# A change to a kernel

A Trainium2 kernel in Tile. Each change is traced through the code before it is run; then its result is given, and at the end why.

## The inputs

From the reference program:

~~~python
D_MODEL = 1024
BATCH = 1
SEQ = 512
DEPTH = 2
HEAD_DIM = 64
N_HEADS_FOX = 8
N_HEADS_MOBA = 8
MIX_WIDTH = (N_HEADS_FOX + N_HEADS_MOBA) * HEAD_DIM
FOX_QKV_W = 3 * N_HEADS_FOX * HEAD_DIM
MOBA_QKV_W = 3 * N_HEADS_MOBA * HEAD_DIM
EVEN_IN_W = FOX_QKV_W + N_HEADS_FOX + MOBA_QKV_W + MIX_WIDTH
Q_BLOCK = 128
MOBA_BLOCK = 256
MOBA_TOPK = 3
ROPE_THETA = 500000.0
ROT_DIM = HEAD_DIM // 4
CONV_WIDTH = 31
CONV_CH = D_MODEL
NORM_EPS = 1e-6
LN_EPS = 1e-5
kernel_name = "fox_moba_conformer_hybrid"
_drawn_inputs = setup_inputs
def setup_inputs(seed: int = 0) -> dict:
    key = jax.random.key(seed)
    ks = jax.random.split(key, 16)
    f32 = jnp.float32
    nrm = lambda k, shape, s: jax.random.normal(k, shape, f32) * s
    return {
        "x": jax.random.normal(ks[0], (BATCH, SEQ, D_MODEL), f32),
        "l0_norm": 1.0 + nrm(ks[1], (D_MODEL,), 0.02),
        "l0_w_in": nrm(ks[2], (D_MODEL, EVEN_IN_W), D_MODEL ** -0.5),
        "l0_b_f": jnp.linspace(2.0, 7.0, N_HEADS_FOX, dtype=f32) + nrm(ks[3], (N_HEADS_FOX,), 0.1),
        "l0_qn_fox": 1.0 + nrm(ks[4], (HEAD_DIM,), 0.02),
        "l0_kn_fox": 1.0 + nrm(ks[5], (HEAD_DIM,), 0.02),
        "l0_qn_moba": 1.0 + nrm(ks[6], (HEAD_DIM,), 0.02),
        "l0_kn_moba": 1.0 + nrm(ks[7], (HEAD_DIM,), 0.02),
        "l0_w_out": nrm(ks[8], (MIX_WIDTH, D_MODEL), MIX_WIDTH ** -0.5),
        "l1_norm": 1.0 + nrm(ks[9], (D_MODEL,), 0.02),
        "l1_w_in": nrm(ks[10], (D_MODEL, 3 * CONV_CH), D_MODEL ** -0.5),
        "l1_conv_w": nrm(ks[11], (CONV_WIDTH, 1, CONV_CH), CONV_WIDTH ** -0.5),
        "l1_conv_b": nrm(ks[12], (CONV_CH,), 0.02),
        "l1_ln_g": 1.0 + nrm(ks[13], (CONV_CH,), 0.02),
        "l1_ln_b": nrm(ks[14], (CONV_CH,), 0.02),
        "l1_w_out": nrm(ks[15], (CONV_CH, D_MODEL), CONV_CH ** -0.5),
    }
def setup_inputs(seed=0):
    import zlib
    import numpy as np
    out = dict(_drawn_inputs(seed))
    spreads = {}
    factors = {'l0_norm': 8.0,
     'l0_qn_fox': 8.0,
     'l0_kn_fox': 8.0,
     'l0_qn_moba': 8.0,
     'l0_kn_moba': 8.0,
     'l1_norm': 23.429,
     'l1_conv_b': 24.31,
     'l1_ln_g': 47.5,
     'l1_ln_b': 49.117}
    for name, (base, spread) in spreads.items():
        noise = np.random.default_rng([zlib.crc32(name.encode()), seed]).standard_normal(out[name].shape)
        drawn = base * np.exp(spread * noise) if base else spread * noise
        out[name] = __import__('jax').numpy.asarray(drawn.astype(out[name].dtype))
    for name, factor in factors.items():
        out[name] = (out[name] * factor).astype(out[name].dtype)
    return out
~~~

## The kernel

This version passes the check below.

~~~python
from contextlib import ExitStack
import concourse.bass as bass
import concourse.tile as tile
from concourse import mybir
from concourse._compat import with_exitstack
from concourse.masks import make_identity
F32 = mybir.dt.float32
F32R = mybir.dt.float32r
BF = mybir.dt.bfloat16
I32 = mybir.dt.int32
AF = mybir.ActivationFunctionType
ALU = mybir.AluOpType
AX = mybir.AxisListType
P = 128
S = 512
NT = S // P
D = 1024
KC = D // P
HD = 64
NH = 8
WIN0 = 4104
CONV = 31
NORM_EPS = 1e-6
LN_EPS = 1e-5
BIG = 1e30
WC = 256
WPAD = 260
POOLT = [11] * 8
DMAS = range(22, 34)
APARTS = 2
TMB = 5
NU = 3
def SPLIT_ENG(i, nc):
    if i in DMAS:
        return None
    return nc.gpsimd if (2 <= i < 16 and i % 2 == 0) or i in (17, 18, 19) else nc.vector
PB = 4
PTB = 4
STK = 1
HP = None
HP1 = None
WPARTS = 1
BK = (3, 2, 2)
PACE = (0.5, 0.7, 0.7, 0.5)
@with_exitstack
def tile_kernel(ctx: ExitStack, tc: tile.TileContext, x, l0_norm, l0_w_in, l0_b_f, l0_qn_fox,
                l0_kn_fox, l0_qn_moba, l0_kn_moba, l0_w_out, l1_norm, l1_w_in, l1_conv_w,
                l1_conv_b, l1_ln_g, l1_ln_b, l1_w_out, rope_tab, out):
    nc = tc.nc
    V, A, G, T, SY = nc.vector, nc.scalar, nc.gpsimd, nc.tensor, nc.sync
    xr = x.rearrange("b s d -> (b s) d")
    outr = out.rearrange("b s d -> (b s) d")
    consts = ctx.enter_context(tc.tile_pool(name="consts", bufs=1))
    main = ctx.enter_context(tc.tile_pool(name="main", bufs=1))
    small = ctx.enter_context(tc.tile_pool(name="small", bufs=4))
    dram = ctx.enter_context(tc.tile_pool(name="dram", bufs=1, space=bass.MemoryType.DRAM))
    ps = ctx.enter_context(tc.tile_pool(name="ps", bufs=1, space=bass.MemoryType.PSUM))
    def bank(tag, bufs):
        return ps.tile([P, 512], F32, tag=tag, name=tag, bufs=bufs)
    def mmbank():
        return bank("mm", BK[0])
    def tpbank():
        return bank("tp", BK[1])
    def sbank():
        return bank("s", BK[2])
    def bc_row(src, n, parts=P):
        return bass.AP(tensor=src.tensor, offset=src.offset, ap=[[0, parts], [1, n]])
    l1p = []
    def flat(pool, dt, tag, n, bufs, wide=WPAD):
        x = pool.tile([P, KC * wide], dt, tag=tag, name=tag, bufs=bufs)
        return x[:, :KC * n].rearrange("p (k n) -> p k n", k=KC)
    def load_w(src, row, c0, n, parts):
        st = flat(main, F32, "wst", n, 2)
        m = KC // parts
        for k in range(0, KC, m):
            ap = bass.AP(tensor=src.tensor, offset=src.offset + c0 + k * P * row,
                         ap=[[row, P], [row * P, m], [1, n]])
            SY.dma_start(st[:, k:k + m, :], ap)
        return st, n
    def split_w(w, ring, eng, parts):
        st, n = w
        if ring == "main":
            hi, lo = flat(main, F32R, "whi", n, 2), flat(main, F32R, "wlo", n, 2)
        else:
            hi, lo = (flat(l1p[0], F32R, "wx", n, 4, WC) for _ in range(2))
        m = KC // parts
        for k in range(0, KC, m):
            ks = slice(k, k + m)
            A.activation(hi[:, ks], st[:, ks], AF.Copy)
            if eng is None:
                A.activation(lo[:, ks], st[:, ks], AF.Copy, scale=-1.0)
            else:
                eng.tensor_tensor(lo[:, ks], st[:, ks], hi[:, ks].bitcast(F32), op=ALU.subtract)
        if eng is None:
            G.dma_start(lo.bitcast(F32), st, accum_op=ALU.add)
        return hi, lo
    def big(name, dt=F32):
        return main.tile([P, KC, S], dt, tag="big", name=name, bufs=3)
    attn = tc.tile_pool(name="attn", bufs=1)
    at = attn.__enter__()
    grow0 = at.tile([1, D], F32, tag="pt", name="grow0", bufs=PTB)
    SY.dma_start(grow0, bc_row(l0_norm, D, 1))
    xt = []
    for t in range(NT):
        xt.append(at.tile([P, D], F32, tag="qk", name="xt", bufs=4))
    def fetch_x(t):
        SY.dma_start(xt[t], xr[t * P:(t + 1) * P, :])
    FQ, FK, FV, MQ, MK, MV, GT = 0, 512, 1024, 1544, 2056, 2568, 3080
    wsrc = [(l0_w_in, WIN0, c, n) for c, n in (
        (MQ, WC), (MK, WC), (MV, WC), (MQ + WC, WC), (MK + WC, WC), (MV + WC, WC),
        (FV + 260, 260), (FQ, WC), (FK, WC), (FV, 260), (FQ + WC, WC), (FK + WC, WC),
        (GT, WC), (GT + WC, WC), (GT + 2 * WC, WC), (GT + 3 * WC, WC))]
    wsrc += [(l0_w_out, D, c * WC, WC) for c in range(4)]
    for c in range(4):
        wsrc += [(l1_w_in, 3 * D, c * WC, WC), (l1_w_in, 3 * D, D + c * WC, WC)]
    wsrc += [(l1_w_in, 3 * D, 2 * D + c * WC, WC) for c in range(4)]
    wsrc += [(l1_w_out, D, c * WC, WC) for c in range(4)]
    rings = ["main"] * 16 + ["main", "main", "x", "x"] * 3 + ["main", "main", "x", "x"] + ["main"] * 4
    raw, wts = {}, {}
    def fetch(i):
        if i < len(wsrc):
            raw[i] = load_w(*wsrc[i], 4 if i == 0 else 1)
    def split(i):
        if i < len(wsrc):
            wts[i] = split_w(raw.pop(i), rings[i], SPLIT_ENG(i, nc), APARTS if i in DMAS else 4 if i == 0 or 17 <= i < 24 else WPARTS)
    fetch_x(0)
    fetch(0)
    fetch_x(1)
    fetch_x(2)
    fetch_x(3)
    fetch(1)
    identf = consts.tile([P, P], F32, name="identf")
    make_identity(nc, identf)
    identb = consts.tile([P, P], BF, name="identb")
    V.tensor_copy(identb, identf)
    jp = at.tile([P, S], I32, tag="p", name="jp", bufs=PB)
    G.iota(jp, pattern=[[1, S]], base=0, channel_multiplier=-1)
    maskb = consts.tile([P, P], BF, name="maskb")
    V.tensor_scalar(maskb, jp[:, :P], 0.0, BIG, op0=ALU.is_gt, op1=ALU.mult)
    tri = consts.tile([P, S], F32, name="tri")
    V.tensor_scalar(tri, jp, 0.0, None, op0=ALU.is_ge)
    mhalf = consts.tile([P, 32], F32, name="mhalf")
    V.memset(mhalf, -0.5)
    grows = at.tile([4, 2, HD], F32, tag="sq", name="grows", bufs=2)
    for i, g in enumerate((l0_qn_fox, l0_kn_fox, l0_qn_moba, l0_kn_moba)):
        SY.dma_start(grows[i:i + 1], bass.AP(tensor=g.tensor, offset=g.offset,
                                             ap=[[0, 1], [0, 2], [1, HD]]))
    gains = consts.tile([P, 4], F32, name="gains")
    pgn = bank("o", 1)
    T.transpose(pgn[:, :4], grows.rearrange("g h d -> g (h d)"), identf[:4, :4])
    V.tensor_copy(gains, pgn[:, :4])
    rope = consts.tile([P, 2, NT, 16], F32, name="rope")
    SY.dma_start(rope, rope_tab)
    grope = consts.tile([P, 2, 16], F32, name="grope")
    for i, g in enumerate((l0_qn_moba, l0_kn_moba)):
        SY.dma_start(grope[:, i, :], bc_row(g, 16))
    bfb = consts.tile([P, NH], F32, name="bfb")
    SY.dma_start(bfb, bc_row(l0_b_f, NH))
    ropeA, ropeB = [], []
    for i in range(2):
        a = consts.tile([P, NT, 16], F32, name=f"ropeA{i}")
        G.tensor_tensor(a, rope[:, 0], grope[:, i, None, :].to_broadcast([P, NT, 16]), op=ALU.mult)
        b = consts.tile([P, NT, 16], F32, name=f"ropeB{i}")
        for h in range(2):
            o, s = slice(8 * h, 8 * h + 8), slice(8 - 8 * h, 16 - 8 * h)
            G.tensor_tensor(b[:, :, o], rope[:, 1, :, o],
                            grope[:, i, None, s].to_broadcast([P, NT, 8]), op=ALU.mult)
        ropeA.append(a)
        ropeB.append(b)
    for h in range(2):
        for i in (2, 3):
            V.memset(gains[h * HD:h * HD + 16, i:i + 1], 1.0)
    gsc = consts.tile([P, 4], F32, name="gsc")
    for i in range(4):
        V.tensor_scalar(gsc[:, i:i + 1], gains[:, i:i + 1], -0.125 if i % 2 == 0 else 1.0, None,
                        op0=ALU.mult)
    def rms_scale(xin, junk):
        ss = small.tile([P, 1], F32, tag="ss", name="ss")
        A.activation(junk, xin, AF.Square, accum_out=ss)
        return rms_rstd(ss)
    def rms_rstd(ss):
        v = small.tile([P, 1], F32, tag="vv", name="vv")
        V.tensor_scalar(v, ss, 1.0 / D, NORM_EPS, op0=ALU.mult, op1=ALU.add)
        r = small.tile([P, 1], F32, tag="rr", name="rr")
        G.tensor_tensor(r, v, mhalf[:, :1], op=ALU.pow)
        return r
    def to_channels(src, dhi, dlo, t):
        for half in range(2):
            pt = tpbank()
            for j in range(4):
                k = half * 4 + j
                T.transpose(pt[:, j * P:(j + 1) * P], src[:, k * P:(k + 1) * P], identf)
            ptv = pt.rearrange("p (k t) -> p k t", k=4)
            oh = dhi[:, half * 4:half * 4 + 4, t * P:(t + 1) * P]
            ol = dlo[:, half * 4:half * 4 + 4, t * P:(t + 1) * P]
            A.activation(oh, ptv, AF.Copy)
            V.tensor_tensor(ol, ptv, oh.bitcast(F32), op=ALU.subtract)
    ones1 = consts.tile([1, P], F32, name="ones1")
    V.memset(ones1, 1.0)
    def gain_rows(row):
        pg = [sbank(), sbank()]
        for h in range(2):
            T.matmul(pg[h], ones1, row[:, h * 512:h * 512 + 512], start=True, stop=True)
        return pg
    def scaled(dst, xin, r, pg):
        for h in range(2):
            cs = slice(h * 512, h * 512 + 512)
            V.scalar_tensor_tensor(dst[:, cs], xin[:, cs], r, pg[h], op0=ALU.mult, op1=ALU.mult)
    hhi, hlo = big("hhi", F32R), big("hlo", F32R)
    pg0 = gain_rows(grow0)
    for t in range(NT):
        hn = at.tile([P, D], F32, tag="v", name="hn", bufs=2)
        r = rms_scale(xt[t], hn)
        scaled(hn, xt[t], r, pg0)
        to_channels(hn, hhi, hlo, t)
        if t == 0:
            split(0)
    def tok_mm(po, n, ahi, alo, t, w):
        whi, wlo = w
        ts = slice(t * P, (t + 1) * P)
        for k in range(KC):
            T.matmul(po, ahi[:, k, ts], whi[:, k, :n], start=k == 0, stop=False)
            T.matmul(po, ahi[:, k, ts], wlo[:, k, :n], start=False, stop=False)
            T.matmul(po, alo[:, k, ts], whi[:, k, :n], start=False, stop=k == KC - 1)
    def ch_mm(po, ahi, alo, w, ct, c0=0, n=S):
        whi, wlo = w
        cs = slice(ct * P, (ct + 1) * P)
        for k in range(KC):
            a, b = ahi[:, k, c0:c0 + n], alo[:, k, c0:c0 + n]
            T.matmul(po, whi[:, k, cs], a, start=k == 0, stop=False)
            T.matmul(po, whi[:, k, cs], b, start=False, stop=False)
            T.matmul(po, wlo[:, k, cs], a, start=False, stop=k == KC - 1)
    qk = {}
    vt = {}
    zf = consts.tile([P, NT, NH], F32, name="zf")
    def qk_chunk(i, key, rope_i=None):
        w = wts.pop(i)
        raw_t = at.tile([P, NT, WC], F32, tag="qk", name="qk", bufs=4)
        ss = small.tile([P, NT, 4], F32, tag="ssq", name="ssq")
        for t in range(NT):
            po = mmbank()
            tok_mm(po[:, :WC], WC, hhi, hlo, t, w)
            A.activation(raw_t[:, t, :], po[:, :WC], AF.Copy)
            sq = at.tile([P, WC], F32, tag="sq", name="sq", bufs=2)
            A.activation(sq, po[:, :WC], AF.Square)
            V.reduce_sum(ss[:, t, :], sq.rearrange("p (h d) -> p h d", h=4), axis=AX.X)
            if t < NT - 1:
                yield
        v = small.tile([P, NT, 4], F32, tag="vq", name="vq")
        V.tensor_scalar(v, ss, 1.0 / HD, NORM_EPS, op0=ALU.mult, op1=ALU.add)
        r = small.tile([P, NT, 4], F32, tag="rq", name="rq")
        G.tensor_tensor(r, v, mhalf[:, :16].rearrange("p (t h) -> p t h", t=NT), op=ALU.pow)
        r4 = raw_t.rearrange("p t (h d) -> p t h d", h=4)
        V.tensor_tensor(r4, r4, r[:, :, :, None].to_broadcast([P, NT, 4, HD]), op=ALU.mult)
        if rope_i is not None:
            ta = at.tile([P, NT, 4, 16], F32, tag="ta", name="ta", bufs=1)
            tb = at.tile([P, NT, 4, 16], F32, tag="tb", name="tb", bufs=1)
            bcA = ropeA[rope_i][:, :, None, :].to_broadcast([P, NT, 4, 16])
            G.tensor_tensor(ta, r4[:, :, :, 0:16], bcA, op=ALU.mult)
            for h in range(2):
                o, s = slice(8 * h, 8 * h + 8), slice(8 - 8 * h, 16 - 8 * h)
                G.tensor_tensor(tb[:, :, :, o], r4[:, :, :, s],
                                ropeB[rope_i][:, :, None, o].to_broadcast([P, NT, 4, 8]),
                                op=ALU.mult)
            G.tensor_tensor(r4[:, :, :, 0:16], ta, tb, op=ALU.add)
        qk[key] = raw_t
        yield
    def v_chunk(i, grp, c, n):
        w = wts.pop(i)
        if grp not in vt:
            vt[grp] = at.tile([P, NT, 512], F32, tag="v", name="v", bufs=2)
        for t in range(NT):
            po = mmbank()
            tok_mm(po[:, :n], n, hhi, hlo, t, w)
            c0 = 0 if c == 0 else (260 if n == 260 else WC)
            m = min(n, 512 - c0)
            A.activation(vt[grp][:, t, c0:c0 + m], po[:, :m], AF.Copy)
            if m < n:
                V.tensor_copy(zf[:, t, :], po[:, m:n])
            if t == NT - 1 and n > m:
                forget()
            yield
    cdram = dram.tile([NH, S], F32, name="cdram")
    def forget():
        z = consts.tile([P, NT, NH], F32, name="fz")
        V.tensor_tensor(z, zf, bfb[:, None, :].to_broadcast([P, NT, NH]), op=ALU.add)
        na = consts.tile([P, NT, NH], F32, name="fna")
        V.scalar_tensor_tensor(na, z, -1.0, z, op0=ALU.mult, op1=ALU.min)
        e = consts.tile([P, NT, NH], F32, name="fe")
        A.activation(e, na, AF.Exp)
        u = consts.tile([P, NT, NH], F32, name="fu")
        V.tensor_scalar(u, e, 1.0, None, op0=ALU.add)
        ln = consts.tile([P, NT, NH], F32, name="fln")
        A.activation(ln, u, AF.Ln)
        d = consts.tile([P, NT, NH], F32, name="fd")
        V.scalar_tensor_tensor(d, u, -1.0, e, op0=ALU.add, op1=ALU.subtract)
        ru = consts.tile([P, NT, NH], F32, name="fru")
        V.reciprocal(ru, u)
        V.tensor_tensor(d, d, ru, op=ALU.mult)
        V.tensor_tensor(d, d, ln, op=ALU.subtract)
        lf = consts.tile([P, NT, NH], F32, name="lf")
        V.scalar_tensor_tensor(lf, z, 0.0, d, op0=ALU.min, op1=ALU.add)
        pc = bank("o", 1)
        for t in range(NT):
            T.matmul(pc[:NH, t * P:S], lf[:, t, :], tri[:, :S - t * P], start=t == 0,
                     stop=t == NT - 1, skip_group_check=True)
        ct = at.tile([NH, S], F32, tag="cb", name="ct", bufs=2)
        V.tensor_copy(ct, pc[:NH, :])
        SY.dma_start(cdram, ct)
    ot = big("ot")
    ev = [0]
    last_exp = [None]
    def stacks(grp, pr, gi):
        q = qk[grp, "q", pr // 2]
        k = qk[grp, "k", pr // 2]
        cs = slice((pr % 2) * P, (pr % 2) * P + P)
        out_ = {}
        pq = tpbank()
        for t in range(NT):
            T.transpose(pq[:, t * P:(t + 1) * P], q[:, t, cs], identf)
        gq = gsc[:, gi:gi + 1]
        gk = gsc[:, gi + 1:gi + 2]
        halves = (slice(0, HD), slice(HD, P))
        for h in range(2):
            n, o = halves[h], halves[1 - h]
            s = at.tile([P, S], F32R, tag=f"qs{h}", name=f"qs{h}", bufs=2)
            A.activation(s[n], pq[n], AF.Copy, scale=gq[n])
            V.scalar_tensor_tensor(s[o], pq[n], gq[n], s[n].bitcast(F32), op0=ALU.mult,
                                   op1=ALU.subtract)
            out_["q", h] = s
        pk = tpbank()
        for t in range(NT):
            T.transpose(pk[:, t * P:(t + 1) * P], k[:, t, cs], identf)
        kl = at.tile([P, S], F32R, tag="kl", name="kl", bufs=2)
        for h in range(2):
            n, o = halves[h], halves[1 - h]
            s = at.tile([P, S], F32R, tag=f"ks{h}", name=f"ks{h}", bufs=2)
            A.activation(s[n], pk[n], AF.Copy, scale=gk[n])
            A.activation(s[o], pk[n], AF.Copy, scale=gk[n])
            V.scalar_tensor_tensor(kl[n], pk[n], gk[n], s[n].bitcast(F32), op0=ALU.mult,
                                   op1=ALU.subtract)
            out_["k", h] = s
        out_["kl"] = kl
        return out_
    def tile_of(grp, t, h, st, cb, pt):
        n = slice(h * HD, (h + 1) * HD)
        ts = slice(t * P, (t + 1) * P)
        w = (t + 1) * P
        wm = max(w, 256)
        po = sbank()
        T.matmul(po[:, :wm], st["q", h][:, ts], st["k", h][:, :wm], start=True, stop=False,
                 skip_group_check=True)
        T.matmul(po[:, :wm], st["q", h][n, ts], st["kl"][n, :wm], start=False, stop=False,
                 skip_group_check=True)
        T.matmul(po[:, ts], identb, maskb, start=False, stop=True, skip_group_check=True)
        p = at.tile([P, S], F32, tag="p", name="p", bufs=PB)
        nm = small.tile([P, 1], F32, tag="nm", name="nm")
        if cb is not None:
            V.tensor_tensor_reduce(p[:, :w], po[:, :w], cb[:, :w], 1.0, 3e38, ALU.add, ALU.min, nm)
            src = p[:, :w]
        else:
            V.tensor_reduce(nm, po[:, :w], axis=AX.X, op=ALU.min)
            src = po[:, :w]
        sm = small.tile([P, 1], F32, tag="sm", name="sm")
        last_exp[0] = A.activation(p[:, :w], src, AF.Exp, bias=nm, scale=-1.0, accum_out=sm)
        r = small.tile([P, 1], F32, tag="rs", name="rs")
        V.reciprocal(r, sm)
        V.tensor_scalar(p[:, :w], p[:, :w], r, None, op0=ALU.mult)
        tp = tpbank()
        for j in range(t + 1):
            T.transpose(tp[:, j * P:(j + 1) * P], p[:, j * P:(j + 1) * P], identf)
        dst = pt[:, 0:t + 1, ts]
        srcv = tp[:, :w].rearrange("p (k q) -> p k q", q=P)
        ev[0] += 1
        if ev[0] % 2:
            A.activation(dst, srcv, AF.Copy)
        else:
            V.tensor_copy(dst, srcv)
    pairs = [("moba", 0, 2, 4), ("moba", 1, 2, 5), ("moba", 2, 2, 6), ("moba", 3, 2, 7),
             ("fox", 0, 0, 0), ("fox", 1, 0, 1), ("fox", 2, 0, 2), ("fox", 3, 0, 3)]
    sts = {}
    def attention():
        for i, (grp, pr, gi, slot) in enumerate(pairs):
            if i not in sts:
                advance(need_qk[i])
                sts[i] = stacks(grp, pr, gi)
            st = sts.pop(i)
            pts, cbs = [], []
            for h in range(2):
                pts.append(at.tile([P, NT, S], F32, tag="pt", name="pt", bufs=PTB))
                cb = None
                if grp == "fox":
                    hd = 2 * pr + h
                    cb = at.tile([P, S], F32, tag="cb", name="cb", bufs=2)
                    SY.dma_start(cb, cdram[hd:hd + 1, :].to_broadcast([P, S]))
                cbs.append(cb)
            for t in range(NT):
                for h in range(2):
                    tile_of(grp, t, h, st, cbs[h], pts[h])
                    yield
                if t == STK and i + 1 < len(pairs):
                    advance(need_qk[i + 1])
                    g2, p2, i2, _ = pairs[i + 1]
                    with tc.high_priority(HP):
                        sts[i + 1] = stacks(g2, p2, i2)
            advance(need_v[i])
            po = bank("o", 1)
            for kt in range(NT):
                for h in range(2):
                    hd = 2 * pr + h
                    T.matmul(po[h * HD:(h + 1) * HD, kt * P:],
                             vt[grp][:, kt, hd * HD:(hd + 1) * HD], pts[h][:, kt, kt * P:],
                             start=kt == 0, stop=kt == NT - 1, skip_group_check=True)
            A.activation(ot[:, slot, :], po, AF.Copy)
    graw = {}
    def gate_chunk(i, c):
        w = wts.pop(i)
        graw[c] = at.tile([P, 2, S], F32, tag="qk", name="graw", bufs=4)
        for ct in range(2):
            po = mmbank()
            ch_mm(po, hhi, hlo, w, ct)
            V.tensor_copy(graw[c][:, ct, :], po)
            yield
    def step(i, f, *a):
        fetch(i + 2)
        split(i + 1)
        f(i, *a)
    def dense():
        for i, f, a in ((0, qk_chunk, (("moba", "q", 0), 0)), (1, qk_chunk, (("moba", "k", 0), 1)),
                        (2, v_chunk, ("moba", 0, WC)),
                        (3, qk_chunk, (("moba", "q", 1), 0)), (4, qk_chunk, (("moba", "k", 1), 1)),
                        (5, v_chunk, ("moba", 1, WC)),
                        (6, v_chunk, ("fox", 1, 260)), (7, qk_chunk, (("fox", "q", 0),)),
                        (8, qk_chunk, (("fox", "k", 0),)), (9, v_chunk, ("fox", 0, 260)),
                        (10, qk_chunk, (("fox", "q", 1),)), (11, qk_chunk, (("fox", "k", 1),)),
                        (12, gate_chunk, (0,)), (13, gate_chunk, (1,)), (14, gate_chunk, (2,)),
                        (15, gate_chunk, (3,))):
            fetch(i + 2)
            split(i + 1)
            yield from f(i, *a)
    need_qk = (8, 8, 20, 20, 36, 36, 48, 48)
    need_v = (12, 12, 24, 24, 40, 40, 40, 40)
    dn, done = dense(), 0
    def advance(n):
        nonlocal done
        while done < min(n, 64):
            next(dn, None)
            done += 1
    att = attention()
    total = 0.0
    for tl in range(64):
        with tc.high_priority(HP):
            next(att)
        total = max(total, done) + PACE[tl // 16]
        advance(int(total))
    with tc.high_priority(HP):
        next(att, None)
    advance(10 ** 6)
    mhi, mlo = big("mhi", F32R), big("mlo", F32R)
    for k in range(KC):
        g = graw[k // 2][:, k % 2, :]
        with tc.issue_after(last_exp[0].ins):
            A.activation(g, g, AF.Silu)
        V.tensor_tensor(ot[:, k, :], ot[:, k, :], g, op=ALU.mult)
        A.activation(mhi[:, k, :], ot[:, k, :], AF.Copy)
        V.tensor_tensor(mlo[:, k, :], ot[:, k, :], mhi[:, k, :].bitcast(F32), op=ALU.subtract)
    attn.__exit__(None, None, None)
    l1 = ctx.enter_context(tc.tile_pool(name="l1", bufs=1))
    l1p.append(l1)
    grow1 = l1.tile([P, D], F32, name="grow1")
    SY.dma_start(grow1, bc_row(l1_norm, D))
    x1 = l1.tile([P, NT, D], F32, name="x1")
    for t in range(NT):
        SY.dma_start(x1[:, t, :], xr[t * P:(t + 1) * P, :])
    cwr = l1.tile([CONV, D], F32, tag="hn", name="cwr", bufs=1)
    SY.dma_start(cwr, l1_conv_w.rearrange("w o c -> (w o) c"))
    vrow = l1.tile([3 * KC, P], F32, name="vrow")
    for i, s in enumerate((l1_conv_b, l1_ln_g, l1_ln_b)):
        SY.dma_start(vrow[i * KC:(i + 1) * KC, :], s.rearrange("(k p) -> k p", p=P))
    cw = l1.tile([P, KC, 32], F32, name="cw")
    vecs = l1.tile([P, 3, KC], F32, name="vecs")
    pcw = sbank()
    for c in range(KC):
        T.transpose(pcw[:, c * 32:c * 32 + CONV], cwr[:, c * P:(c + 1) * P], identf[:CONV, :CONV])
    V.tensor_copy(cw[:, :, :CONV], pcw[:, :KC * 32].rearrange("p (k w) -> p k w", k=KC)[:, :, :CONV])
    pvc = sbank()
    T.transpose(pvc[:, :3 * KC], vrow, identf[:3 * KC, :3 * KC])
    V.tensor_copy(vecs.rearrange("p a b -> p (a b)"), pvc[:, :3 * KC])
    cbias, lng, lnb = vecs[:, 0, :], vecs[:, 1, :], vecs[:, 2, :]
    nhi, nlo = big("nhi", F32R), l1.tile([P, KC, S], F32R, name="nlo")
    ssp = l1.tile([P, NT, 4], F32, name="ssp")
    def out0(i, c, t):
        po = mmbank()
        tok_mm(po[:, :WC], WC, mhi, mlo, t, wts[i])
        xs = x1[:, t, c * WC:(c + 1) * WC]
        V.tensor_tensor(xs, po[:, :WC], xs, op=ALU.add)
        jk = l1.tile([P, WC], F32, tag="tm", name="jk", bufs=TMB)
        A.activation(jk, xs, AF.Square, accum_out=ssp[:, t, c:c + 1])
    def norm1(t):
        ss = small.tile([P, 1], F32, tag="ss", name="ss1")
        V.reduce_sum(ss, ssp[:, t, :], axis=AX.X)
        r = rms_rstd(ss)
        hn = l1.tile([P, D], F32, tag="hn", name="hn", bufs=1)
        V.scalar_tensor_tensor(hn, x1[:, t, :], r, grow1, op0=ALU.mult, op1=ALU.mult)
        to_channels(hn, nhi, nlo, t)
    PADL = 32
    OFF = PADL - (CONV - 1)
    ups = []
    for b in range(NU):
        u = l1.tile([P, PADL + S], F32, tag=f"u{b}", name=f"u{b}")
        V.memset(u[:, :PADL], 0.0)
        ups.append(u)
    stats = l1.tile([P, NT, KC, 6], F32, name="stats")
    def glu(ct, wv, wg, pv, pg, n0, n):
        u = ups[ct % NU]
        for c0 in range(n0, n0 + n, 256):
            ch_mm(pg[:, c0:c0 + 256], nhi, nlo, wg, ct % 2, c0, 256)
            ch_mm(pv[:, c0:c0 + 256], nhi, nlo, wv, ct % 2, c0, 256)
        sg = l1.tile([P, S], F32, tag="sg", name="sg", bufs=2)
        A.activation(sg[:, :n], pg[:, n0:n0 + n], AF.Sigmoid)
        V.tensor_tensor(u[:, PADL + n0:PADL + n0 + n], pv[:, n0:n0 + n], sg[:, :n], op=ALU.mult)
    def conv(ct, acc, pacc, n0, n):
        u = ups[ct % NU]
        nv = CONV - POOLT[ct]
        o = slice(n0, n0 + n)
        def tap(i):
            return u[:, OFF + i + n0:OFF + i + n0 + n], cw[:, ct, i:i + 1]
        v, w = tap(0)
        V.tensor_scalar(acc[:, o], v, w, cbias[:, ct:ct + 1], op0=ALU.mult, op1=ALU.add)
        v, w = tap(nv)
        A.activation(pacc[:, o], v, AF.Copy, scale=w)
        for i in range(1, nv):
            v, w = tap(i)
            V.scalar_tensor_tensor(acc[:, o], v, w, acc[:, o], op0=ALU.mult, op1=ALU.add)
        for i in range(nv + 1, CONV):
            tm = l1.tile([P, S], F32, tag="tm", name="tm", bufs=TMB)
            v, w = tap(i)
            A.activation(tm[:, :n], v, AF.Copy, scale=w)
            G.tensor_tensor(pacc[:, o], pacc[:, o], tm[:, :n], op=ALU.add)
        V.tensor_tensor(pacc[:, o], acc[:, o], pacc[:, o], op=ALU.add)
    def conv_out(ct, pacc):
        pt = tpbank()
        for t in range(NT):
            T.transpose(pt[:, t * P:(t + 1) * P], pacc[:, t * P:(t + 1) * P], identf)
        for t in range(NT):
            V.bn_stats(stats[:, t, ct, :], pt[:, t * P:(t + 1) * P])
        A.activation(ctok[:, :, ct * P:(ct + 1) * P], pt.rearrange("p (t c) -> p t c", t=NT), AF.Copy)
    def new_pacc():
        return l1.tile([P, S], F32, tag="pacc", name="pacc", bufs=2)
    nf, nsp = [18], [17]
    def ahead(n):
        while nsp[0] < n:
            split(nsp[0])
            nsp[0] += 1
            fetch(nf[0])
            nf[0] += 1
    ahead(18)
    for t in range(NT):
        out0(16, 0, t)
    ahead(20)
    for t in range(NT):
        out0(17, 1, t)
    ahead(22)
    HT = S // 2
    for t in range(NT):
        if t == 3:
            pv0, pg0 = mmbank(), mmbank()
            glu(0, wts[20], wts[21], pv0, pg0, 0, HT)
        out0(18, 2, t)
        out0(19, 3, t)
        with tc.high_priority(HP1):
            norm1(t)
    ctok = main.tile([P, NT, D], F32, tag="big", name="ctok", bufs=3)
    zs = big("zs")
    def z_chunk(i, c):
        w = wts.pop(i)
        for j in range(2):
            ct = 2 * c + j
            po = mmbank()
            ch_mm(po, nhi, nlo, w, j)
            A.activation(zs[:, ct, :], po, AF.Copy)
    ahead(24)
    accs = [sbank(), sbank()]
    paccs = [new_pacc(), new_pacc()]
    pv1, pg1 = mmbank(), bank("o", 1)
    glu(1, wts[20], wts[21], pv1, pg1, 0, HT)
    conv(0, accs[0], paccs[0], 0, HT)
    glu(0, wts[20], wts[21], pv0, pg0, HT, HT)
    conv(1, accs[1], paccs[1], 0, HT)
    glu(1, wts[20], wts[21], pv1, pg1, HT, HT)
    ahead(26)
    for ct in range(2):
        conv(ct, accs[ct], paccs[ct], HT, HT)
        conv_out(ct, paccs[ct])
    for c in range(1, 4):
        i = 20 + 2 * c
        for j in range(2):
            glu(2 * c + j, wts[i], wts[i + 1], mmbank(), mmbank(), 0, S)
        ahead(i + 6)
        for j in range(2):
            acc, pacc = sbank(), new_pacc()
            conv(2 * c + j, acc, pacc, 0, S)
            conv_out(2 * c + j, pacc)
    for c in range(4):
        z_chunk(28 + c, c)
        ahead(min(33 + c, 34))
    uhi = [l1.tile([P, KC, HT], F32R, tag="wx", name="uhi", bufs=4) for _ in range(2)]
    ulo = [l1.tile([P, KC, HT], F32R, tag="wx", name="ulo", bufs=4) for _ in range(2)]
    mv = l1.tile([P, NT, 2], F32, name="mv")
    for t in range(NT):
        V.bn_aggr(mv[:, t, :], stats[:, t, :, :])
    vv = l1.tile([P, NT], F32, name="lnv")
    V.tensor_scalar(vv, mv[:, :, 1], LN_EPS, None, op0=ALU.add)
    rs = l1.tile([P, NT], F32, name="lnr")
    G.tensor_tensor(rs, vv, mhalf[:, :NT], op=ALU.pow)
    for k in range(KC):
        A.activation(zs[:, k, :], zs[:, k, :], AF.Silu)
    for h in range(2):
        hs = slice(h * HT, h * HT + HT)
        for t in (2 * h, 2 * h + 1):
            V.tensor_scalar(ctok[:, t, :], ctok[:, t, :], mv[:, t, 0:1], rs[:, t:t + 1],
                            op0=ALU.subtract, op1=ALU.mult)
        for k in range(KC):
            pt = tpbank()
            for t in range(2):
                T.transpose(pt[:, t * P:(t + 1) * P], ctok[:, 2 * h + t, k * P:(k + 1) * P], identf)
            c = l1.tile([P, HT], F32, tag="c", name="c", bufs=3)
            A.activation(c, pt[:, :HT], AF.Silu, bias=lnb[:, k:k + 1], scale=lng[:, k:k + 1])
            V.tensor_tensor(c, c, zs[:, k, hs], op=ALU.mult)
            A.activation(uhi[h][:, k, :], c, AF.Copy)
            V.tensor_tensor(ulo[h][:, k, :], c, uhi[h][:, k, :].bitcast(F32), op=ALU.subtract)
    def out1_chunk(i, c):
        w = wts.pop(i)
        for t in range(NT):
            po = mmbank()
            tok_mm(po[:, :WC], WC, uhi[t // 2], ulo[t // 2], t % 2, w)
            xs = x1[:, t, c * WC:(c + 1) * WC]
            V.tensor_tensor(xs, po[:, :WC], xs, op=ALU.add)
            SY.dma_start(outr[t * P:(t + 1) * P, c * WC:(c + 1) * WC], xs)
    for c in range(4):
        out1_chunk(32 + c, c)
        ahead(min(36, 35 + c))
_INS = ["x", "l0_norm", "l0_w_in", "l0_b_f", "l0_qn_fox", "l0_kn_fox", "l0_qn_moba", "l0_kn_moba",
        "l0_w_out", "l1_norm", "l1_w_in", "l1_conv_w", "l1_conv_b", "l1_ln_g", "l1_ln_b", "l1_w_out"]
def _rope_table():
    import numpy as np
    inv = (500000.0 ** (-np.arange(8) / 8.0)).astype(np.float32)
    ang = (np.arange(S, dtype=np.float32)[:, None] * inv[None, :]).astype(np.float64)
    c, s = np.cos(ang), np.sin(ang)
    tab = np.stack([np.concatenate([c, c], 1), np.concatenate([-s, s], 1)])
    tab = tab.reshape(2, NT, P, 16).transpose(2, 0, 1, 3)
    return np.ascontiguousarray(tab.astype(np.float32))
def kernel(**inputs):
    import numpy as _np
    import concourse.bacc as _bacc
    import concourse.tile as _tile
    from concourse import mybir as _mybir
    from concourse.bass_utils import run_bass_kernel_spmd as _run
    nc = _bacc.Bacc("TRN2", target_bir_lowering=False, num_devices=1)
    arrays, args = {}, []
    host = {n: _np.ascontiguousarray(inputs[n]) for n in _INS}
    host["rope_tab"] = _rope_table()
    for name, a in host.items():
        arrays[f"in_{name}_dram"] = a
        args.append(nc.dram_tensor(f"in_{name}_dram", a.shape, _mybir.dt.from_np(a.dtype),
                                   kind="ExternalInput").ap())
    args.append(nc.dram_tensor("out_0_dram", (1, S, D), _mybir.dt.float32, kind="ExternalOutput").ap())
    with _tile.TileContext(nc, schedule_with_timeline_sim=True) as tc:
        tile_kernel(tc, *args)
    r = _run(nc, [arrays], core_ids=[0])
    return r.results[0]["out_0_dram"]
~~~

## The check

Each version is built for the chip and then run in the instruction-level simulator with its race detector on. The run must end, and the outputs must be finite and agree with the reference within bounds. A version can fail by a data race, a semaphore race, a deadlock, NaN or inf, wrong values, a read of memory that it has not written, or a refusal by the build. The simulator fills memory that was never written with NaN and refuses most reads of bytes that still belong to an earlier tile. Tile gives a tile its slot at its first write; tiles of one tag take their slots in the order in which the code first writes them, while other ready work may be reordered; a deadlock over slots is found when the kernel is built. The race detector takes semaphore waits and drains, with what follows from them, as order. Queue order serves between TensorE's matmuls and transposes, except in the row-tile case below; on another engine it does not order a compute instruction's write after an earlier compute instruction's read, whatever the distance. It also counts as data races, when nothing orders them, two engines on one PSUM bank and 32-partition quadrant, reads included; two matmuls from different row tiles of one tiling mode into one bank and quadrant; and two Pool instructions in which different Q7 cores both read or both write the same 16 partitions, the cores being counted from each operand's start partition. A wait on an engine's compute instruction covers its earlier compute instructions. Most reads of SBUF or PSUM bytes last written under another tensor's name are refused, padding included.

## Change 1, to the kernel above

~~~diff
--- before.py
+++ after.py
@@ -33,14 +33,22 @@
 def SPLIT_ENG(i, nc):
     if i in DMAS:
         return None
-    return nc.gpsimd if (2 <= i < 16 and i % 2 == 0) or i in (17, 18, 19) else nc.vector
+    return nc.gpsimd if (i < 16 and i % 2 == 0) or i in (17, 18, 19) else nc.vector
+def XLO(t, nc):
+    return nc.vector
 PB = 4
 PTB = 4
 STK = 1
+SP3 = 23
+GLO = ()
+KO = 3
+KORD = (4, 5, 6, 7, 0, 1, 2, 3)
+SPR = 1
+WARM = 7
+WARM2 = 2
 HP = None
 HP1 = None
-WPARTS = 1
-BK = (3, 2, 2)
+WPARTS = 4
 PACE = (0.5, 0.7, 0.7, 0.5)
 @with_exitstack
 def tile_kernel(ctx: ExitStack, tc: tile.TileContext, x, l0_norm, l0_w_in, l0_b_f, l0_qn_fox,
@@ -57,15 +65,19 @@
     ps = ctx.enter_context(tc.tile_pool(name="ps", bufs=1, space=bass.MemoryType.PSUM))
     def bank(tag, bufs):
         return ps.tile([P, 512], F32, tag=tag, name=tag, bufs=bufs)
+    l1p = []
+    turn = [0]
+    def stbank():
+        return bank("st", 1)
     def mmbank():
-        return bank("mm", BK[0])
+        turn[0] += 1
+        return stbank() if l1p and turn[0] % 3 == 0 else bank("mm", 2)
     def tpbank():
-        return bank("tp", BK[1])
+        return bank("tp", 2)
     def sbank():
-        return bank("s", BK[2])
+        return bank("s", 2)
     def bc_row(src, n, parts=P):
         return bass.AP(tensor=src.tensor, offset=src.offset, ap=[[0, parts], [1, n]])
-    l1p = []
     def flat(pool, dt, tag, n, bufs, wide=WPAD):
         x = pool.tile([P, KC * wide], dt, tag=tag, name=tag, bufs=bufs)
         return x[:, :KC * n].rearrange("p (k n) -> p k n", k=KC)
@@ -98,13 +110,15 @@
         return main.tile([P, KC, S], dt, tag="big", name=name, bufs=3)
     attn = tc.tile_pool(name="attn", bufs=1)
     at = attn.__enter__()
-    grow0 = at.tile([1, D], F32, tag="pt", name="grow0", bufs=PTB)
-    SY.dma_start(grow0, bc_row(l0_norm, D, 1))
+    grow0 = at.tile([KC, P], F32, tag="cb", name="grow0", bufs=2)
+    SY.dma_start(grow0, l0_norm.rearrange("(k p) -> k p", p=P))
     xt = []
     for t in range(NT):
         xt.append(at.tile([P, D], F32, tag="qk", name="xt", bufs=4))
-    def fetch_x(t):
-        SY.dma_start(xt[t], xr[t * P:(t + 1) * P, :])
+    def fetch_x(t, parts):
+        m = D // parts
+        for c in range(0, D, m):
+            SY.dma_start(xt[t][:, c:c + m], xr[t * P:(t + 1) * P, c:c + m])
     FQ, FK, FV, MQ, MK, MV, GT = 0, 512, 1024, 1544, 2056, 2568, 3080
     wsrc = [(l0_w_in, WIN0, c, n) for c, n in (
         (MQ, WC), (MK, WC), (MV, WC), (MQ + WC, WC), (MK + WC, WC), (MV + WC, WC),
@@ -123,24 +137,24 @@
     def split(i):
         if i < len(wsrc):
             wts[i] = split_w(raw.pop(i), rings[i], SPLIT_ENG(i, nc), APARTS if i in DMAS else 4 if i == 0 or 17 <= i < 24 else WPARTS)
-    fetch_x(0)
+    fetch_x(0, 2)
     fetch(0)
-    fetch_x(1)
-    fetch_x(2)
-    fetch_x(3)
+    for t in range(1, NT):
+        fetch_x(t, 1)
     fetch(1)
     identf = consts.tile([P, P], F32, name="identf")
     make_identity(nc, identf)
     identb = consts.tile([P, P], BF, name="identb")
     V.tensor_copy(identb, identf)
-    jp = at.tile([P, S], I32, tag="p", name="jp", bufs=PB)
-    G.iota(jp, pattern=[[1, S]], base=0, channel_multiplier=-1)
+    def distance(n):
+        jp = at.tile([P, S], I32, tag="p", name="jp", bufs=PB)
+        G.iota(jp[:, :n], pattern=[[1, n]], base=0, channel_multiplier=-1)
+        return jp[:, :n]
     maskb = consts.tile([P, P], BF, name="maskb")
-    V.tensor_scalar(maskb, jp[:, :P], 0.0, BIG, op0=ALU.is_gt, op1=ALU.mult)
-    tri = consts.tile([P, S], F32, name="tri")
-    V.tensor_scalar(tri, jp, 0.0, None, op0=ALU.is_ge)
+    V.tensor_scalar(maskb, distance(P), 0.0, BIG, op0=ALU.is_gt, op1=ALU.mult)
     mhalf = consts.tile([P, 32], F32, name="mhalf")
     V.memset(mhalf, -0.5)
+    A.activation(small.tile([P, 1], F32, tag="vv", name="first"), mhalf[:, :1], AF.Square)
     grows = at.tile([4, 2, HD], F32, tag="sq", name="grows", bufs=2)
     for i, g in enumerate((l0_qn_fox, l0_kn_fox, l0_qn_moba, l0_kn_moba)):
         SY.dma_start(grows[i:i + 1], bass.AP(tensor=g.tensor, offset=g.offset,
@@ -174,10 +188,6 @@
     for i in range(4):
         V.tensor_scalar(gsc[:, i:i + 1], gains[:, i:i + 1], -0.125 if i % 2 == 0 else 1.0, None,
                         op0=ALU.mult)
-    def rms_scale(xin, junk):
-        ss = small.tile([P, 1], F32, tag="ss", name="ss")
-        A.activation(junk, xin, AF.Square, accum_out=ss)
-        return rms_rstd(ss)
     def rms_rstd(ss):
         v = small.tile([P, 1], F32, tag="vv", name="vv")
         V.tensor_scalar(v, ss, 1.0 / D, NORM_EPS, op0=ALU.mult, op1=ALU.add)
@@ -193,35 +203,61 @@
             ptv = pt.rearrange("p (k t) -> p k t", k=4)
             oh = dhi[:, half * 4:half * 4 + 4, t * P:(t + 1) * P]
             ol = dlo[:, half * 4:half * 4 + 4, t * P:(t + 1) * P]
-            A.activation(oh, ptv, AF.Copy)
+            last[0] = A.activation(oh, ptv, AF.Copy)
             V.tensor_tensor(ol, ptv, oh.bitcast(F32), op=ALU.subtract)
-    ones1 = consts.tile([1, P], F32, name="ones1")
-    V.memset(ones1, 1.0)
-    def gain_rows(row):
-        pg = [sbank(), sbank()]
+    idle = at.tile([P, 512], BF, tag="p", name="idle", bufs=PB)
+    V.memset(idle, 0.0)
+    pw = mmbank()
+    for _ in range(WARM):
+        T.matmul(pw, idle[:, :P], idle, start=True, stop=True)
+    hhi, hlo = big("hhi", F32R), big("hlo", F32R)
+    gcol = consts.tile([P, KC], F32, name="gcol")
+    pg = sbank()
+    T.transpose(pg[:, :KC], grow0, identf[:KC, :KC])
+    V.tensor_copy(gcol, pg[:, :KC])
+    rinv = consts.tile([P, NT], F32, name="rinv")
+    ssx = consts.tile([P, NT], F32, name="ssx")
+    rdram = dram.tile([NT, P], F32, name="rdram")
+    rbc = at.tile([P, S], F32, name="rbc")
+    for t in range(NT):
+        hn = at.tile([P, KC, P], F32, tag="v", name="hn", bufs=2)
         for h in range(2):
-            T.matmul(pg[h], ones1, row[:, h * 512:h * 512 + 512], start=True, stop=True)
-        return pg
-    def scaled(dst, xin, r, pg):
-        for h in range(2):
-            cs = slice(h * 512, h * 512 + 512)
-            V.scalar_tensor_tensor(dst[:, cs], xin[:, cs], r, pg[h], op0=ALU.mult, op1=ALU.mult)
-    hhi, hlo = big("hhi", F32R), big("hlo", F32R)
-    pg0 = gain_rows(grow0)
-    for t in range(NT):
-        hn = at.tile([P, D], F32, tag="v", name="hn", bufs=2)
-        r = rms_scale(xt[t], hn)
-        scaled(hn, xt[t], r, pg0)
-        to_channels(hn, hhi, hlo, t)
+            pt = tpbank()
+            for j in range(4):
+                k = h * 4 + j
+                T.transpose(pt[:, j * P:(j + 1) * P], xt[t][:, k * P:(k + 1) * P], identf)
+            ks, ts = slice(h * 4, h * 4 + 4), slice(t * P, (t + 1) * P)
+            if t == 0:
+                for _ in range(WARM2):
+                    T.matmul(pw, idle[:, :P], idle, start=True, stop=True)
+            V.tensor_tensor(hn[:, ks], pt.rearrange("p (k t) -> p k t", k=4),
+                            gcol[:, ks, None].to_broadcast([P, 4, P]), op=ALU.mult)
+            A.activation(hhi[:, ks, ts], hn[:, ks], AF.Copy)
+            XLO(t, nc).tensor_tensor(hlo[:, ks, ts], hn[:, ks], hhi[:, ks, ts].bitcast(F32),
+                                     op=ALU.subtract)
         if t == 0:
             split(0)
-    def tok_mm(po, n, ahi, alo, t, w):
+        junk = at.tile([P, D], F32, tag="pt", name="junk", bufs=PTB)
+        A.activation(junk, xt[t], AF.Square, accum_out=ssx[:, t:t + 1])
+        v = small.tile([P, 1], F32, tag="vv", name="vv")
+        V.tensor_scalar(v, ssx[:, t:t + 1], 1.0 / D, NORM_EPS, op0=ALU.mult, op1=ALU.add)
+        G.tensor_tensor(rinv[:, t:t + 1], v, mhalf[:, :1], op=ALU.pow)
+    def spread_rinv():
+        pr = tpbank()
+        T.transpose(pr[:NT, :P], rinv, identf)
+        rt = at.tile([NT, P], F32, name="rt")
+        V.tensor_scalar(rt, pr[:NT, :P], 0.5, None, op0=ALU.mult)
+        SY.dma_start(rdram, rt)
+        SY.dma_start(rbc, rdram.rearrange("(o t) p -> o (t p)", o=1).to_broadcast([P, S]))
+    def tok_mm(po, n, ahi, alo, t, w, late=False, order=range(KC), first=True, last=True):
         whi, wlo = w
         ts = slice(t * P, (t + 1) * P)
-        for k in range(KC):
-            T.matmul(po, ahi[:, k, ts], whi[:, k, :n], start=k == 0, stop=False)
-            T.matmul(po, ahi[:, k, ts], wlo[:, k, :n], start=False, stop=False)
-            T.matmul(po, alo[:, k, ts], whi[:, k, :n], start=False, stop=k == KC - 1)
+        prods = [(a, b, k) for k in order for a, b in ((ahi, whi), (ahi, wlo), (alo, whi))]
+        if late:
+            prods = [(a, b, k) for a, b in ((ahi, whi), (alo, whi), (ahi, wlo)) for k in range(KC)]
+        for i, (a, b, k) in enumerate(prods):
+            T.matmul(po, a[:, k, ts], b[:, k, :n], start=first and i == 0,
+                     stop=last and i == len(prods) - 1)
     def ch_mm(po, ahi, alo, w, ct, c0=0, n=S):
         whi, wlo = w
         cs = slice(ct * P, (ct + 1) * P)
@@ -239,10 +275,10 @@
         ss = small.tile([P, NT, 4], F32, tag="ssq", name="ssq")
         for t in range(NT):
             po = mmbank()
-            tok_mm(po[:, :WC], WC, hhi, hlo, t, w)
-            A.activation(raw_t[:, t, :], po[:, :WC], AF.Copy)
+            tok_mm(po[:, :WC], WC, hhi, hlo, t, w, i == 0)
+            A.activation(raw_t[:, t, :], po[:, :WC], AF.Copy, scale=rinv[:, t:t + 1])
             sq = at.tile([P, WC], F32, tag="sq", name="sq", bufs=2)
-            A.activation(sq, po[:, :WC], AF.Square)
+            A.activation(sq, po[:, :WC], AF.Square, scale=rinv[:, t:t + 1])
             V.reduce_sum(ss[:, t, :], sq.rearrange("p (h d) -> p h d", h=4), axis=AX.X)
             if t < NT - 1:
                 yield
@@ -274,9 +310,9 @@
             tok_mm(po[:, :n], n, hhi, hlo, t, w)
             c0 = 0 if c == 0 else (260 if n == 260 else WC)
             m = min(n, 512 - c0)
-            A.activation(vt[grp][:, t, c0:c0 + m], po[:, :m], AF.Copy)
+            A.activation(vt[grp][:, t, c0:c0 + m], po[:, :m], AF.Copy, scale=rinv[:, t:t + 1])
             if m < n:
-                V.tensor_copy(zf[:, t, :], po[:, m:n])
+                V.tensor_scalar(zf[:, t, :], po[:, m:n], rinv[:, t:t + 1], None, op0=ALU.mult)
             if t == NT - 1 and n > m:
                 forget()
             yield
@@ -300,6 +336,8 @@
         V.tensor_tensor(d, d, ln, op=ALU.subtract)
         lf = consts.tile([P, NT, NH], F32, name="lf")
         V.scalar_tensor_tensor(lf, z, 0.0, d, op0=ALU.min, op1=ALU.add)
+        tri = at.tile([P, S], F32, tag="p", name="tri", bufs=PB)
+        V.tensor_scalar(tri, distance(S), 0.0, None, op0=ALU.is_ge)
         pc = bank("o", 1)
         for t in range(NT):
             T.matmul(pc[:NH, t * P:S], lf[:, t, :], tri[:, :S - t * P], start=t == 0,
@@ -309,13 +347,13 @@
         SY.dma_start(cdram, ct)
     ot = big("ot")
     ev = [0]
-    last_exp = [None]
+    last = [None, None]
     def stacks(grp, pr, gi):
         q = qk[grp, "q", pr // 2]
         k = qk[grp, "k", pr // 2]
         cs = slice((pr % 2) * P, (pr % 2) * P + P)
         out_ = {}
-        pq = tpbank()
+        pq = stbank()
         for t in range(NT):
             T.transpose(pq[:, t * P:(t + 1) * P], q[:, t, cs], identf)
         gq = gsc[:, gi:gi + 1]
@@ -328,7 +366,7 @@
             V.scalar_tensor_tensor(s[o], pq[n], gq[n], s[n].bitcast(F32), op0=ALU.mult,
                                    op1=ALU.subtract)
             out_["q", h] = s
-        pk = tpbank()
+        pk = stbank()
         for t in range(NT):
             T.transpose(pk[:, t * P:(t + 1) * P], k[:, t, cs], identf)
         kl = at.tile([P, S], F32R, tag="kl", name="kl", bufs=2)
@@ -362,7 +400,7 @@
             V.tensor_reduce(nm, po[:, :w], axis=AX.X, op=ALU.min)
             src = po[:, :w]
         sm = small.tile([P, 1], F32, tag="sm", name="sm")
-        last_exp[0] = A.activation(p[:, :w], src, AF.Exp, bias=nm, scale=-1.0, accum_out=sm)
+        A.activation(p[:, :w], src, AF.Exp, bias=nm, scale=-1.0, accum_out=sm)
         r = small.tile([P, 1], F32, tag="rs", name="rs")
         V.reciprocal(r, sm)
         V.tensor_scalar(p[:, :w], p[:, :w], r, None, op0=ALU.mult)
@@ -373,9 +411,9 @@
         srcv = tp[:, :w].rearrange("p (k q) -> p k q", q=P)
         ev[0] += 1
         if ev[0] % 2:
-            A.activation(dst, srcv, AF.Copy)
+            last[0] = A.activation(dst, srcv, AF.Copy)
         else:
-            V.tensor_copy(dst, srcv)
+            last[1] = V.tensor_copy(dst, srcv)
     pairs = [("moba", 0, 2, 4), ("moba", 1, 2, 5), ("moba", 2, 2, 6), ("moba", 3, 2, 7),
              ("fox", 0, 0, 0), ("fox", 1, 0, 1), ("fox", 2, 0, 2), ("fox", 3, 0, 3)]
     sts = {}
@@ -419,12 +457,12 @@
         for ct in range(2):
             po = mmbank()
             ch_mm(po, hhi, hlo, w, ct)
-            V.tensor_copy(graw[c][:, ct, :], po)
+            g = graw[c][:, ct, :]
+            V.tensor_tensor(g, po, rbc, op=ALU.mult)
+            e = at.tile([P, S], F32, tag="e", name="e", bufs=1)
+            A.activation(e, g, AF.Tanh)
+            V.scalar_tensor_tensor(g, e, 1.0, g, op0=ALU.add, op1=ALU.mult)
             yield
-    def step(i, f, *a):
-        fetch(i + 2)
-        split(i + 1)
-        f(i, *a)
     def dense():
         for i, f, a in ((0, qk_chunk, (("moba", "q", 0), 0)), (1, qk_chunk, (("moba", "k", 0), 1)),
                         (2, v_chunk, ("moba", 0, WC)),
@@ -437,6 +475,8 @@
                         (15, gate_chunk, (3,))):
             fetch(i + 2)
             split(i + 1)
+            if i == SPR:
+                spread_rinv()
             yield from f(i, *a)
     need_qk = (8, 8, 20, 20, 36, 36, 48, 48)
     need_v = (12, 12, 24, 24, 40, 40, 40, 40)
@@ -457,13 +497,13 @@
         next(att, None)
     advance(10 ** 6)
     mhi, mlo = big("mhi", F32R), big("mlo", F32R)
-    for k in range(KC):
-        g = graw[k // 2][:, k % 2, :]
-        with tc.issue_after(last_exp[0].ins):
-            A.activation(g, g, AF.Silu)
-        V.tensor_tensor(ot[:, k, :], ot[:, k, :], g, op=ALU.mult)
-        A.activation(mhi[:, k, :], ot[:, k, :], AF.Copy)
-        V.tensor_tensor(mlo[:, k, :], ot[:, k, :], mhi[:, k, :].bitcast(F32), op=ALU.subtract)
+    for k in KORD:
+        V.tensor_tensor(ot[:, k, :], ot[:, k, :], graw[k // 2][:, k % 2, :], op=ALU.mult)
+        with tc.issue_after(last[0].ins):
+            A.activation(mhi[:, k, :], ot[:, k, :], AF.Copy)
+        eng = G if k in GLO else V
+        with tc.issue_after(last[1].ins):
+            eng.tensor_tensor(mlo[:, k, :], ot[:, k, :], mhi[:, k, :].bitcast(F32), op=ALU.subtract)
     attn.__exit__(None, None, None)
     l1 = ctx.enter_context(tc.tile_pool(name="l1", bufs=1))
     l1p.append(l1)
@@ -482,16 +522,18 @@
     pcw = sbank()
     for c in range(KC):
         T.transpose(pcw[:, c * 32:c * 32 + CONV], cwr[:, c * P:(c + 1) * P], identf[:CONV, :CONV])
-    V.tensor_copy(cw[:, :, :CONV], pcw[:, :KC * 32].rearrange("p (k w) -> p k w", k=KC)[:, :, :CONV])
+    V.tensor_scalar(cw[:, :, :CONV], pcw[:, :KC * 32].rearrange("p (k w) -> p k w", k=KC)[:, :, :CONV],
+                    0.5, None, op0=ALU.mult)
     pvc = sbank()
     T.transpose(pvc[:, :3 * KC], vrow, identf[:3 * KC, :3 * KC])
     V.tensor_copy(vecs.rearrange("p a b -> p (a b)"), pvc[:, :3 * KC])
     cbias, lng, lnb = vecs[:, 0, :], vecs[:, 1, :], vecs[:, 2, :]
     nhi, nlo = big("nhi", F32R), l1.tile([P, KC, S], F32R, name="nlo")
     ssp = l1.tile([P, NT, 4], F32, name="ssp")
-    def out0(i, c, t):
-        po = mmbank()
-        tok_mm(po[:, :WC], WC, mhi, mlo, t, wts[i])
+    def out0(i, c, t, po=None):
+        if po is None:
+            po = mmbank()
+            tok_mm(po[:, :WC], WC, mhi, mlo, t, wts[i], order=KORD)
         xs = x1[:, t, c * WC:(c + 1) * WC]
         V.tensor_tensor(xs, po[:, :WC], xs, op=ALU.add)
         jk = l1.tile([P, WC], F32, tag="tm", name="jk", bufs=TMB)
@@ -517,8 +559,9 @@
             ch_mm(pg[:, c0:c0 + 256], nhi, nlo, wg, ct % 2, c0, 256)
             ch_mm(pv[:, c0:c0 + 256], nhi, nlo, wv, ct % 2, c0, 256)
         sg = l1.tile([P, S], F32, tag="sg", name="sg", bufs=2)
-        A.activation(sg[:, :n], pg[:, n0:n0 + n], AF.Sigmoid)
-        V.tensor_tensor(u[:, PADL + n0:PADL + n0 + n], pv[:, n0:n0 + n], sg[:, :n], op=ALU.mult)
+        A.activation(sg[:, :n], pg[:, n0:n0 + n], AF.Tanh, scale=0.5)
+        V.scalar_tensor_tensor(u[:, PADL + n0:PADL + n0 + n], sg[:, :n], 1.0, pv[:, n0:n0 + n],
+                               op0=ALU.add, op1=ALU.mult)
     def conv(ct, acc, pacc, n0, n):
         u = ups[ct % NU]
         nv = CONV - POOLT[ct]
@@ -554,9 +597,15 @@
             nsp[0] += 1
             fetch(nf[0])
             nf[0] += 1
-    ahead(18)
+    with tc.issue_after(last[0].ins):
+        ahead(18)
+    pos = [mmbank() for _ in range(KO)]
+    for k in KORD:
+        for t in range(KO):
+            tok_mm(pos[t][:, :WC], WC, mhi, mlo, t, wts[16], order=(k,),
+                   first=k == KORD[0], last=k == KORD[-1])
     for t in range(NT):
-        out0(16, 0, t)
+        out0(16, 0, t, pos[t] if t < KO else None)
     ahead(20)
     for t in range(NT):
         out0(17, 1, t)
@@ -564,10 +613,13 @@
     HT = S // 2
     for t in range(NT):
         if t == 3:
-            pv0, pg0 = mmbank(), mmbank()
+            pv0, pg0 = bank("mm", 2), bank("mm", 2)
+            ahead(SP3)
             glu(0, wts[20], wts[21], pv0, pg0, 0, HT)
-        out0(18, 2, t)
-        out0(19, 3, t)
+        for i, c in ((18, 2), (19, 3)):
+            po = stbank() if t == 3 else mmbank()
+            tok_mm(po[:, :WC], WC, mhi, mlo, t, wts[i], order=KORD)
+            out0(i, c, t, po)
         with tc.high_priority(HP1):
             norm1(t)
     ctok = main.tile([P, NT, D], F32, tag="big", name="ctok", bufs=3)
@@ -579,10 +631,12 @@
             po = mmbank()
             ch_mm(po, nhi, nlo, w, j)
             A.activation(zs[:, ct, :], po, AF.Copy)
-    ahead(24)
+    with tc.issue_after(last[0].ins):
+        ahead(24)
     accs = [sbank(), sbank()]
     paccs = [new_pacc(), new_pacc()]
-    pv1, pg1 = mmbank(), bank("o", 1)
+    pv1, pg1 = stbank(), bank("o", 1)
+    turn[0] = 0
     glu(1, wts[20], wts[21], pv1, pg1, 0, HT)
     conv(0, accs[0], paccs[0], 0, HT)
     glu(0, wts[20], wts[21], pv0, pg0, HT, HT)
~~~

### Trace

1. Hunks, in order.
- Constants: split engine for even i<16 (now i=0 too) is Pool; WPARTS 4; SP3, KO, KORD, WARM.
- PSUM: tags mm 2, tp 2, s 2, o 1, new st 1; `mmbank` picks st every third call once `l1p` is filled.
- `grow0` [8,128] in tag cb; x fetched in parts; `distance(n)` builds jp; `tri` moves to `forget`, tag p; dummy tile `first` in vv.
- Prologue: `idle`, `pw` warm matmuls, `gcol`, `rinv`, `ssx`, `rdram`, `rbc`; hhi/hlo hold x*gain without the row scale.
- `spread_rinv`; `tok_mm` gains late/order/first/last; rinv applied at evacuations.
- `stacks` uses st; `last` replaces `last_exp`; the gate uses tanh with tag e; closing loop in KORD order.
- Layer 1: cw halved, tanh GLU, `pos` groups, `ahead(SP3)` at t==3, st banks for pv1 and two po, `turn[0] = 0`.

2. PSUM total: 2+2+2+1+1 = 8 banks of 2 KiB. Fits exactly.

3. SBUF, bytes per partition in the attention phase. Main: six w tiles of 8320 = 49920, big 3*16384 = 49152; together 99072. Attn: qk 16384, pt 32768, v 16384, cb 4096, p 8192, sq 2048, ta+tb 2048, qs 8192, ks 8192, kl 4096, e 2048, rbc 2048, rt 512; together 107008. Consts with 32-byte padding: identf 512, identb 256, maskb 256, mhalf 128, gains 32, rope 512, grope 128, bfb 32, ropeA/B 1024, gsc 32, gcol/rinv/ssx 96, zf 128, eight forget tiles 1024; together 4160. Small: six 32-byte tags and three 64-byte tags, times 4 = 1536. Total 211776. The Trainium skill's SBUF page gives about 208 KiB usable = 212992. It fits by about 1,200 bytes. The l1 pool sums to 104320, below attn's 107008. Tight, but inside.

4. Prologue arithmetic. `l0_norm.rearrange("(k p) -> k p", p=P)` transposed through `identf[:KC, :KC]` gives gcol[p,k] = gain[128k+p]. hn[:, k] is channel block k of x transposed, so the multiply matches. One PSUM input (pt) and one SBUF input, legal for VectorE. `ssx[:, t]` is the sum of x squared and `rinv` is (mean+eps)^-0.5. The row scale commutes with the product, so `scale=rinv[:, t:t + 1]` in qk and v chunks, and the `tensor_scalar` for zf, restore the old values. Both Copy and Square outputs carry the scale.

5. Warm matmuls: `V.memset(idle, 0.0)` writes all of idle before the first read, `pw` is never read, and each matmul has start=True. The WARM2 trips at t=0 write pw again on the same engine from the same row tile; queue order serves. `first` is written and never read. Does either strand a slot? Both have a last accessor in the prologue, so they are released.

6. Does rbc hold the right numbers before use? `spread_rinv` runs at i == 1: rinv [128,4] is transposed to [4,128], times 0.5, to rdram, then row-major "(t p)" broadcast to [128,512]. First reader is gate chunk 12, later in program order. All columns of rinv were written in the t loop. Gate: g = z/2, e = tanh(z/2), (e+1)*g = z*sigmoid(z). It equals Silu, and graw is [channel, token], matching rbc's free axis. The in-place STT reads and writes identical elements.

7. `forget`: `distance(S)` writes jp, then tri. Both take tag p, 4 slots. It runs inside `advance`, between `tile_of` calls, so no p tile is half used in program order; tri's last reader is the pc matmul, on the o bank, whose earlier holders have finished. No cycle. jp is wholly written by iota over n columns, and only n are read.

8. st in stacks: pq's readers (A and V for both heads) precede pk's first write. One slot suffices. In the same attention phase `l1p` is empty, so mmbank stays on mm.

9. `pos = [mmbank() for _ in range(KO)]`: three consecutive turns contain exactly one multiple of 3, so two mm and one st, distinct banks whatever the starting count. For k=4: start at i==0 in each. For k=0: neither. For k=3: stop at i=2. Three open groups are in separate banks, so no `first_mm` clears another. `out0(16, 0, 3)` takes its bank after pos readers that come earlier in code.

10. t==3: pv0 and pg0 hold both mm banks until glu(0) second half. Between, the two po use st one after another, then pv1 = st and pg1 = o. No mmbank call intervenes. After `turn[0] = 0`, glu(2) gets mm,mm; glu(3) st,mm; glu(4) mm,st. Always two distinct banks. Closes.

11. `ahead(SP3)` at t==3. nsp=22, so split(22) in ring x, fetch(23). Tag wx has 4 slots, all held by hi/lo of 18 and 19. Their last readers, `tok_mm(..., wts[i])` at t=3, stand after split(22) in the code. Does this deadlock? The first write of 22's hi waits for the release of one of 18's two tiles. That release needs tok_mm(18, t=3): it needs mhi, mlo, wts[18] and the st bank. The previous st holder is an earlier po or pos, read by `V.tensor_tensor(xs, ...)`. Nothing there depends on split 22. glu(0) in between uses wts 20 and 21 from the main ring and nhi columns 0..255 from norm1(0), norm1(1). fetch(23) takes 21's wst slot, free after split(21). No later wx tile is written before 22, so tag order holds. ACT order is chosen by the scheduler, which may place other ready ACT work first. The wait is inverted against code order but acyclic.

12. The issue_after edges: `last[0]` is `tile_of`'s final ACT evacuation and `last[1]` its final V one, both earlier. The closing loop's V instructions follow `last[1]`. At `ahead(24)` last[0] is the ACT copy in norm1(3), which does not need split 23. Split 23's wx slots come from 19, read at t=3. No edge points backwards. Parameter `last` of tok_mm shadows only locally.

13. GLU: (tanh(g/2)+1)*v = 2*sigmoid(g)*v, and cw is scaled by 0.5 over all 31 taps, bias untouched. The product is unchanged. Padding columns are zero.

14. qk tag: graw2 takes fox q1's slot. Its first write is dense step 52; stacks(7) comes at tl=52, when done = 52 (steps 0 to 51). Stacks(7) is therefore earlier in code. Fine.

15. Split(0) on Pool reads st and hi in SBUF and writes lo; no PSUM operand. WPARTS 4 only cuts the k range in pairs, covering 0..7. KORD covers each k once in both the matmuls and the mhi/mlo loop.

16. Weighing. The riskiest access is split 22's first write into wx at t==3; it closes because tok_mm with wts[18] and wts[19] has no dependence on it. Second is the SBUF margin of about 1,200 bytes. No certain fault was found in order, values or initialisation, so the forecast is a pass.

Verdict before the run: it passes the check (chance of passing: 82 in 100).

### Result

The version passed the check.

## Why change 1 passed

A near version deadlocked:

~~~text
DeadlockException: Deadlock detected!
Tile mm_4194 (needed by I-4195, InstMatmult from kernel.py::254) is waiting for a slot of tag 'mm' (without tag= or offset=, a tile's tag is its name) of pool 'ps' (bufs=2); all of that tag's slots are held by mm_4113, mm_4114.
Tile wx_4255 (needed by I-4257, InstActivation from kernel.py::96) is waiting for a slot of tag 'wx' (without tag= or offset=, a tile's tag is its name) of pool 'l1' (bufs=4); all of that tag's slots are held by wx_3731, wx_3732, wx_4246, wx_4247.
[cut]
~~~

From that version to this one (the hunks that bear on the fault; 15 others are left out):

~~~diff
--- before.py
+++ after.py
@@ -65,7 +68,9 @@
     l1p = []
     turn = [0]
+    def stbank():
+        return bank("st", 1)
     def mmbank():
-        turn[0] += len(l1p)
-        return bank("mm", 2) if turn[0] % 3 < 2 else bank("st", 1)
+        turn[0] += 1
+        return stbank() if l1p and turn[0] % 3 == 0 else bank("mm", 2)
     def tpbank():
         return bank("tp", 2)
@@ -521,7 +531,8 @@
     nhi, nlo = big("nhi", F32R), l1.tile([P, KC, S], F32R, name="nlo")
     ssp = l1.tile([P, NT, 4], F32, name="ssp")
-    def out0(i, c, t):
-        po = mmbank()
-        tok_mm(po[:, :WC], WC, mhi, mlo, t, wts[i], order=KORD)
+    def out0(i, c, t, po=None):
+        if po is None:
+            po = mmbank()
+            tok_mm(po[:, :WC], WC, mhi, mlo, t, wts[i], order=KORD)
         xs = x1[:, t, c * WC:(c + 1) * WC]
         V.tensor_tensor(xs, po[:, :WC], xs, op=ALU.add)
@@ -596,8 +614,11 @@
     for t in range(NT):
         if t == 3:
-            pv0, pg0 = mmbank(), mmbank()
+            pv0, pg0 = bank("mm", 2), bank("mm", 2)
+            ahead(SP3)
             glu(0, wts[20], wts[21], pv0, pg0, 0, HT)
-        out0(18, 2, t)
-        out0(19, 3, t)
+        for i, c in ((18, 2), (19, 3)):
+            po = stbank() if t == 3 else mmbank()
+            tok_mm(po[:, :WC], WC, mhi, mlo, t, wts[i], order=KORD)
+            out0(i, c, t, po)
         with tc.high_priority(HP1):
             norm1(t)
~~~

The likeliest break was PSUM bank supply at `t == 3`. `pv0` and `pg0` hold both slots of tag `mm` until the second-half `glu(0, ..., HT, HT)`. That call reads `nhi` columns 256 to 511, so it needs `norm1(3)`, which needs `out0` for weights 18 and 19 at t=3. Those two must therefore not ask for `mm`. `po = stbank() if t == 3 else mmbank()` keeps them on the single `st` slot, one after the other.

The near version called `mmbank()` there. Counting its turns from 1 in layer 1, `pv0` and `pg0` are turns 15 and 16 (both `mm`), the 18 product is turn 17 (`st`), and the 19 product is turn 18 (`mm`). That matches the message: `mm_4194`, needed by a matmul, waits while `mm_4113` and `mm_4114` hold both slots. The names are likely `pv0` and `pg0`. `wx_4255` is likely weight 23's first tile, waiting for weight 19's pair `wx_3731`, `wx_3732`, which the stuck product must still read.

The deciding rule, a slot is free only after its tile's last access, comes from the message and the code. The kernel before the change had three `mm` slots, so the third served both products.

On a chip. No chip run of this version is shown, and a pass in the simulator leaves that open.

The trace in hindsight. Step 10 decided it: both `mm` slots are held across `t == 3`, the two products use `st`, and "No mmbank call intervenes" is right. One sentence of step 12 is too wide: of the closing loop's V instructions only the subtraction into `mlo` stands under `issue_after(last[1].ins)`, and the product into `ot` carries no such edge; the finding that no edge points backwards still holds. The SBUF sum of 211776 bytes, the margin of about 1,200, the 104320 of the l1 pool and the 52 dense steps of step 14 all recount. Step 16 ranked split 22's `wx` wait as the riskiest place and did not name the `mm` hold, although step 10 had closed it. Step 11's reordering on ACT rests on the scheduler's stated freedom. The pass settles the doubts over `ahead(SP3)`, the SBUF margin and the `issue_after` edges.

To carry over. When a change cuts a PSUM tag's slots or rotates tags by a counter, list the tiles held across later requests and count which tag each request gets. Every product that the holders' last use depends on must find a slot outside those held.
